# A change to a kernel

A Trainium2 kernel in raw Bass. Each change is traced through the code before it is run; then its result is given, and at the end why.

## The inputs

From the reference program:

~~~python
D_MODEL = 1024
BATCH = 1
SEQ = 2048
DEPTH = 1
DEC_BATCH = 1
DEC_SEQ = 64
PAST_LEN = 512
CHUNK = 64
QBLOCK = 128
HEAD_DIM = 64
N_HEADS = (D_MODEL // 2) // HEAD_DIM
N_KV_HEADS = 2
IDX_HEADS = 8
IDX_DIM = 32
TOPK_MAX = 256
MEM_TOKENS = 256
MEM_HEADS = 4
MEM_WIDTH = MEM_HEADS * HEAD_DIM
POOL_WIDTH = D_MODEL // 4
POOL_GROUPS = 4
POOL_WINDOWS = (2, 4, 8, 16)
POOL_HIST = 15
ATTN_WIDTH = N_HEADS * HEAD_DIM
MIX_WIDTH = POOL_WIDTH + ATTN_WIDTH + MEM_WIDTH
D_FF = 2816
CONV_W = 3
ROPE_THETA = 500000.0
ROT_DIM = HEAD_DIM // 4
IDX_ROT_DIM = IDX_DIM // 4
EPS = 1e-6
SPLITS = (POOL_WIDTH, N_HEADS * HEAD_DIM, N_KV_HEADS * HEAD_DIM, N_KV_HEADS * HEAD_DIM,
          IDX_HEADS * IDX_DIM, IDX_DIM, IDX_HEADS, MEM_WIDTH)
IN_WIDTH = sum(SPLITS)
kernel_name = "hybrid_pool_dsa_memory_streaming_step"
~~~

The reference program's inputs, by name, type and shape:

~~~text
x_prompt: float32 [1, 2048, 1024]
x_sample: float32 [1, 64, 1024]
mem_prompt: float32 [1, 256, 1024]
cache_k: float32 [1, 1, 512, 2, 64]
cache_v: float32 [1, 1, 512, 2, 64]
cache_kidx: float32 [1, 1, 512, 32]
cache_mem_k: float32 [1, 1, 256, 4, 64]
cache_mem_v: float32 [1, 1, 256, 4, 64]
state_pool: float32 [1, 1, 15, 256]
state_ffn_conv: float32 [1, 1, 2, 5632]
norm1: float32 [1, 1024]
w_in: float32 [1, 1024, 1576]
q_norm: float32 [1, 64]
k_norm: float32 [1, 64]
pool_w: float32 [1, 4, 64, 64]
pool_scale: float32 [1, 256]
mem_norm: float32 [1, 1024]
w_mem_k: float32 [1, 1024, 256]
w_mem_v: float32 [1, 1024, 256]
mem_q_norm: float32 [1, 64]
mem_k_norm: float32 [1, 64]
w_out: float32 [1, 1024, 1024]
norm2: float32 [1, 1024]
w_up: float32 [1, 1024, 5632]
conv_w: float32 [1, 3, 5632]
conv_b: float32 [1, 5632]
w_down: float32 [1, 2816, 1024]
~~~

## The kernel

This version passes the check below. Parts that the changes do not touch are left out, as marked.

~~~python
import numpy as np
from contextlib import ExitStack
import concourse.bass as bass
import concourse.mybir as mybir
from concourse.alu_op_type import AluOpType as ALU
F32, F32R, I32 = mybir.dt.float32, mybir.dt.float32r, mybir.dt.int32
ACT = mybir.ActivationFunctionType
AX = mybir.AxisListType
P = 128
D, SEQ, TS, PAST = 1024, 2048, 64, 512
ROWS = SEQ + TS
KC = D // P
NB = SEQ // P
HD, NH, NKV = 64, 8, 2
GQ = NH // NKV
IH, ID = 8, 32
MT, MH = 256, 4
PW, PG, HIST = 256, 4, 15
WINDOWS = (2, 4, 8, 16)
FF = 2816
FT = FF // P
CHUNK = 64
EPS = 1e-6
U0, Q0, K0, V0, QI0, KI0, WI0, QM0, INW = 0, 256, 768, 896, 1024, 1280, 1312, 1320, 1576
GROUPS = ((0, 512), (512, 1024), (1024, 1320), (1320, 1576))
LS = PAST + TS
TOPK_P, TOPK_S = min(256, SEQ // 4), min(256, LS // 4)
# ... lines 28 to 33 stand in the diff
        self.eng, self.sem, self.done = eng, sem, done
    def step(self, instruction):
        instruction.then_inc(self.sem, 1)
        self.done = self.done + 1
        self.eng.wait_ge(self.sem, self.done)
RSQRT_SEED = 1597463007.0
def rsqrt(dve, st, r, v, t, signal=None):
    st.step(dve.tensor_scalar(r.bitcast(I32), v.bitcast(I32), -0.5, RSQRT_SEED, ALU.mult, ALU.add))
    for i in range(4):
        st.step(dve.tensor_tensor(t, r, r, ALU.mult))
        st.step(dve.scalar_tensor_tensor(t, t, -0.5, v, ALU.mult, ALU.mult))
        last = dve.scalar_tensor_tensor(r, t, 1.5, r, ALU.add, ALU.mult)
        if i == 3 and signal is not None:
            last.then_inc(signal, 1)
# ... lines 48 to 53 left out
class Pool_:
    def __init__(self, nc, ctx, tag):
        self.nc, self.ctx, self.tag = nc, ctx, tag
    def sb(self, name, shape, dt=F32):
        return self.ctx.enter_context(self.nc.sbuf_tensor(f"{self.tag}_{name}", shape, dt))
    def ps(self, name, shape, dt=F32):
        return self.ctx.enter_context(self.nc.psum_tensor(f"{self.tag}_{name}", shape, dt))
    def sem(self, name):
        return self.ctx.enter_context(self.nc.semaphore(f"{self.tag}_{name}"))
def clear_semaphores(nc):
    with nc.Block() as block:
        @block.gpsimd
        def _(pool):
            used = sorted(nc.released_uncleared_semaphores)
            assert used == list(range(used[0], used[-1] + 1))
            pool.sem_clear(range(used[0], used[-1] + 1))
def phase_memory(nc, t, keep):
    with ExitStack() as ctx:
# ... lines 72 to 87 left out
        loaded, ident_ready, w_hi, w_lo = m.sem("loaded"), m.sem("ident"), m.sem("w_hi"), m.sem("w_lo")
        squares, xt, x_hi, x_lo, product = m.sem("squares"), m.sem("xt"), m.sem("x_hi"), m.sem("x_lo"), m.sem("product")
        rstd_ready, kv_out, stacked, turned, kept = m.sem("rstd"), m.sem("kv_out"), m.sem("stacked"), m.sem("turned"), m.sem("kept")
        dve_steps, pool_steps, stored = m.sem("dve"), m.sem("pool"), m.sem("stored")
        ident = keep["ident"]
# ... lines 93 to 95 left out
        def _(sp):
# ... lines 97 to 109 left out
            for dst, src in loads:
                sp.dma_start(dst, src, allow_slow_non_contiguous=len(dst.shape) == 2).then_inc(loaded, 16)
# ... lines 112 to 164 left out
        def _(dve):
# ... lines 166 to 179 left out
            for i in range(2):
                dve.wait_ge(product, i + 1)
                st.step(dve.tensor_scalar(kv[:, i, :], ps_kv[:, i, :], rs[:, i:i + 1], None, ALU.mult))
                keys = kv[:, i, 0:256].rearrange("p (h d) -> p h d", d=HD)
# ... lines 184 to 196 left out
            for g in range(7):
                dve.wait_ge(turned, g + 1)
                src = ps_t[:, g % 2, :].rearrange("p (s n) -> p s n", n=P)
# ... lines 200 to 209 left out
def split_rows(dve, st, out, x, n, signal=None):
    st.step(dve.tensor_copy(out[:, :, 0:n], x))
    last = dve.tensor_tensor(out[:, :, n:2 * n], x, out[:, :, 0:n].bitcast(F32), ALU.subtract)
    if signal is not None:
        last.then_inc(signal, 1)
def split_index(dve, st, out, x, key, signal=None):
    hi, lo = ((0, 2), (1, 3)) if key else ((0, 1), (2, 3))
    part = lambda n: out[:, :, ID * n:ID * n + ID]
    for n in hi:
        first = dve.tensor_copy(part(n), x)
    st.step(first)
    for n in lo:
        last = dve.tensor_tensor(part(n), x, part(hi[0]).bitcast(F32), ALU.subtract)
    if signal is not None:
        last.then_inc(signal, 1)
def phase_project(nc, t, keep):
    with ExitStack() as ctx:
# ... lines 227 to 237 left out
        sT = m.sb("sT", [P, NSLOT, P], F32R)
# ... lines 239 to 243 left out
        band, band0, band_old = m.sb("band", [P, PG, P]), m.sb("band0", [P, PG, P]), m.sb("band_old", [P, PG, P])
# ... lines 245 to 253 left out
        heads_ready, turned, read_act, read_dve = m.sem("heads_ready"), m.sem("turned"), m.sem("read_act"), m.sem("read_dve")
        stored = [m.sem("stored0"), m.sem("stored1")]
        cleared, turned_stored, dve_steps, old_ready, pool_out = m.sem("cleared"), m.sem("turned_stored"), m.sem("dve"), m.sem("old_ready"), m.sem("pool_out")
        ident = keep["ident"]
# ... lines 258 to 344 left out
        def _(pool):
            pool.memset(pool_w[:, :, :], 0.0).then_inc(cleared, 1)
            pool.memset(u_old_s[:, :], 0.0).then_inc(cleared, 1)
            def load(n, u, T, i, first=False):
# ... lines 349 to 356 left out
                else:
                    src = t["rope_table"][PAST:LS]
# ... lines 359 to 366 left out
        def _(act):
# ... lines 368 to 388 left out
            def place(n, u, T, i):
                act.wait_ge(turned_stored, 32 * n)
                for g in (0, 2, 4):
                    act.wait_ge(turned, N_T * n + g + 1)
                    src = ps_t[:, 0, :].rearrange("p (s n) -> p s n", n=P)[:, :, 0:T]
# ... lines 394 to 443 left out
        def _(dve):
# ... lines 445 to 452 left out
            for c in range(KC):
                dve.wait_ge(w_hi, c + 1)
                dve.scalar_tensor_tensor(wlo[:, c, :], wraw[:, c % 2, :], gain[:, c:c + 1], whi[:, c, :].bitcast(F32),
                                         ALU.mult, ALU.subtract).then_inc(w_lo, 1)
# ... lines 457 to 465 left out
            def rotate(x1, x2, both, cos, sin, w):
# ... lines 467 to 471 left out
                last = dve.tensor_tensor(both, a, b, ALU.add)
                st.step(last)
            def prepare(n, u, T, i):
                row = pr[0:T, u, :]
                heads = qn[0:T, u, :, :]
                dve.wait_ge(product_read, 4 * n + 4)
                if not (isinstance(n, int) and n < 2):
                    dve.wait_ge(stored[u], 16 * STORES * i)
# ... lines 480 to 493 left out
                qi = row[:, QI0:WI0].rearrange("p (h d) -> p h d", d=ID)
                rotate(qi[:, :, 0:4], qi[:, :, 4:8], qi[:, :, 0:8], rope[0:T, u, 32:40], rope[0:T, u, 40:48], 8)
                w_at = keep["w8"][0:T, bass.ds(n, 1), :].rearrange("p n h -> p (n h)")
                dve.tensor_scalar(w_at, row[:, WI0:QM0], (IH * ID) ** -0.5, None, ALU.mult).then_inc(heads_ready, 1)
# ... lines 498 to 502 left out
            def place(n, u, T, i):
                dve.wait_ge(turned_stored, 32 * n)
                src = ps_t[:, 1, :].rearrange("p (s n) -> p s n", n=P)[:, :, 0:T]
                for g in (1, 3, 5):
                    k = min(4, NSLOT - 4 * g)
                    dve.wait_ge(turned, N_T * n + g + 1)
                    dve.tensor_copy(sT[:, 4 * g:4 * g + k, 0:T], src[:, 0:k, :]).then_inc(read_dve, 1)
                dve.wait_ge(turned, N_T * n + 8)
# ... lines 511 to 516 left out
def segments(width):
    count = -(-width // 512)
    size = -(-width // count)
    size += size % 2
    return [(a, min(a + size, width)) for a in range(0, width, size)]
class Rows:
    def __init__(self, n):
        self.n, self.sample = n, n == NB
        self.T = TS if self.sample else P
        self.S = LS if self.sample else P * (n + 1)
        self.segs = segments(self.S)
        self.tiles = [(a, min(a + P, self.S)) for a in range(0, self.S, P)]
        self.keep = TOPK_S if self.sample else (TOPK_P if self.S > TOPK_P else 0)
        self.groups = [self.tiles[a:a + 4] for a in range(0, len(self.tiles), 4)]
        self.at = SEQ if self.sample else P * n
BLOCKS = [Rows(n) for n in range(NB + 1)]
def phase_attend(nc, t, keep):
    with ExitStack() as ctx:
# ... lines 535 to 549 stand in the diff
        rowsT = m.sb("rowsT", [P, 6, P])
# ... lines 551 to 563 stand in the diff
            segs_before.append(segs_before[-1] + len(b.segs))
            groups_before.append(groups_before[-1] + NH * len(b.groups) + 4)
        def group_index(b, h, g):
# ... lines 567 to 572 stand in the diff
            count = len(b.groups) if h < NH else 2
            for g in range(count):
                index = group_index(b, h, g)
                if index % 2 != e:
                    continue
                eng.wait_ge(turned, index + 1)
                if h == 9:
                    tiles, dst = (4, 2)[g], rowsT[:, 4 * g:4 * g + (4, 2)[g], 0:b.T]
                    if b.n:
                        eng.wait_ge(stored, 16 * b.n)
                    pieces = [(P, dst, ps_p[:, e, 0:P * tiles])]
# ... lines 584 to 596 stand in the diff
                ins.then_inc(copied[e], 1)
        block = ctx.enter_context(nc.Block())
# ... lines 599 to 604 stand in the diff
            last = t["sT"][NB].rearrange("p (s w) -> p s w", w=P)
            sp.dma_start(keep["ksT"][:, :, PAST:LS].bitcast(F32), last[:, SLOT_K:SLOT_KI, 0:TS]).then_inc(keys_loaded, 16)
# ... lines 607 to 624 stand in the diff
                sp.dma_start(t["mixT"][PW:D, b.at:b.at + b.T].rearrange("(c p) n -> p c n", p=P), rowsT[:, :, 0:b.T]).then_inc(stored, 16)
                if b.n + 2 <= NB:
                    load(BLOCKS[b.n + 2])
            sp.wait_ge(stored, 16 * len(BLOCKS))
# ... lines 629 to 646 stand in the diff
                    s, h = pieces[i]
# ... lines 648 to 674 stand in the diff
                keys = keep["ksT"] if b.sample else kT
                for s, (lo, hi) in enumerate(b.segs):
                    n = logit_count(b, h, s)
                    if n >= 2:
                        pe.wait_ge(masked, n - 1)
# ... lines 680 to 686 stand in the diff
                if count > 1:
                    pe.wait_ge(copied[e], count - 1)
                for i, (src, width) in enumerate(pieces):
                    ins = pe.transpose(ps_p[0:width, e, P * i:P * i + T], src, ident[0:T, 0:T])
                ins.then_inc(turned, 1)
            def head_values(b, h):
                u, T = b.n % 2, b.T
# ... lines 694 to 703 stand in the diff
                    e, count = bank_reads(group_index(b, h, g))
                    pe.wait_ge(copied[e], count)
                    if g == 0 and h % GQ == 0:
                        pe.wait_ge(rows_ready, 3 * b.n + h // GQ)
                    for i, (lo, hi) in enumerate(groups[g]):
                        k = 4 * g + i
                        if h < NH:
                            values = (keep["vs"] if b.sample else v)[0:hi - lo, k, :]
                            slot, first, last = h % GQ, k == 0, k == len(b.tiles) - 1
                        else:
# ... lines 714 to 720 stand in the diff
                    if g + 1 < len(groups):
# ... lines 722 to 808 stand in the diff
                if h == NH:
                    dve.wait_ge(logits, first + 1)
                    for half in range(2):
                        ins = dve.tensor_reduce(neg[0:T, u, 8 + 2 * half:10 + 2 * half], ps_l[0:T, half, :].rearrange("p (h n) -> p h n", n=MT), AX.X, ALU.max)
                    ins.then_inc(masked, 1)
# ... lines 814 to 833 stand in the diff
                dve.wait_ge(pv_done, NHEADS * b.n + (GQ * (q + 1) if q < 2 else NHEADS))
                if q == 0 and b.n:
                    dve.wait_ge(turned, groups_before[b.n])
                st.step(dve.reciprocal(inv[0:T, u, 4 * q:4 * q + 4], sums[0:T, u, 4 * q:4 * q + 4]))
                src = ps_o[0:T, :].rearrange("p (h d) -> p h d", d=P)
                dst = rows[0:T, 256 * q:256 * q + 256].rearrange("p (h d) -> p h d", d=HD)
                scale = inv[0:T, u, 4 * q:4 * q + 4].unsqueeze(2).broadcast_to([T, 4, HD])
                if q < 2:
                    dve.tensor_tensor(dst, src[:, :, HD * q:HD * q + HD], scale, ALU.mult).then_inc(rows_ready, 1)
                    return
                for mh in range(MH):
# ... lines 845 to 863 stand in the diff
EDGES = [(a, min(a + P, HALF)) for a in range(0, HALF, P)]
def first(i):
    return isinstance(i, int) and i == 0
def iterations(eng, body, count, steps=None):
    start = steps.done if steps else 0
    body(0)
    per = steps.done - start if steps else 0
    with eng.Fori(1, count) as i:
        if steps:
            steps.done = start + i * per
        body(i)
    if steps:
        steps.done = start + count * per
def row_tiles(ch, starts):
    tiles = []
    cuts = sorted(set(starts) | ({PROMPT_1} if ch else set()) | {HALF})
    for lo, hi in zip(cuts[:-1], cuts[1:]):
        for a in range(lo, hi, P):
            w = min(P, hi - a)
            sample = ch == 1 and a >= PROMPT_1
            tiles.append((a, w, "sample" if sample else "prompt", a - PROMPT_1 if sample else HALF * ch + a))
    return tiles
def phase_mix(nc, t, ch, ident, ones, hT, nhi, nlo):
    with ExitStack() as ctx:
# ... lines 888 to 895 left out
        diag = m.sb("diag", [P, len(EDGES), P])
        ps_h, ps_n = m.ps("ps_h", [P, 2, NS, 512]), m.ps("ps_n", [P, 512])
        pair = lambda name: [m.sem(f"{name}{u}") for u in range(2)]
        mixed, mix_hi, mix_lo, gain_loaded = m.sem("mixed"), m.sem("mix_hi"), m.sem("mix_lo"), m.sem("gain_loaded")
        w_loaded, x_loaded, w_lo, product, kept, added = (pair(n) for n in ("w_loaded", "x_loaded", "w_lo", "product", "kept", "added"))
        summed, scaled, spread, normed, n_hi = (m.sem(n) for n in ("summed", "scaled", "spread", "normed", "n_hi"))
        pool_steps, dve_steps = m.sem("pool"), m.sem("dve")
        block = ctx.enter_context(nc.Block())
        @block.sync
        def _(sp):
# ... lines 906 to 908 left out
            def load(i):
                for u in range(2):
# ... lines 911 to 916 left out
                    for r, (_, w, kind, row) in enumerate(tiles):
                        sp.dma_start(xs[0:w, u, r, :], t[f"x_{kind}"][0, row:row + w, cols]).then_inc(x_loaded[u], 16)
            iterations(sp, load, KC // 2)
        @block.gpsimd
        def _(pool):
            def split(i):
                for u in range(2):
# ... lines 924 to 927 left out
                    pool.tensor_tensor(whi[:, u, :, :], wraw[:, u, :, :], one, ALU.mult).then_inc(pool_steps, 1)
                    pool.wait_ge(pool_steps, 2 * i + u + 1)
                    pool.tensor_tensor(wlo[:, u, :, :], wraw[:, u, :, :], whi[:, u, :, :].bitcast(F32), ALU.subtract).then_inc(w_lo[u], 1)
# ... lines 931 to 960 left out
        def _(act):
# ... lines 962 to 964 left out
            def keep(i):
                for u in range(2):
# ... lines 967 to 969 left out
                    src = ps_h[:, u, :, 0:SUB]
# ... lines 971 to 977 left out
        def _(dve):
# ... lines 979 to 984 left out
            def add(i):
# ... lines 986 to 993 left out
            full = HALF // P
# ... lines 995 to 1005 left out
            def low(c):
# ... lines 1007 to 1015 left out
def phase_feed(nc, t, ch, ident, ones, hT, nhi, nlo, conv, hist):
    with ExitStack() as ctx:
# ... lines 1018 to 1024 left out
        idle = m.sb("idle", [P, 2])
# ... lines 1026 to 1031 left out
        pool_steps, dve_steps, hist_moved = m.sem("pool"), m.sem("dve"), m.sem("hist_moved")
        y_turned, y_kept, stored = m.sem("y_turned"), m.sem("y_kept"), [m.sem("stored0"), m.sem("stored1")]
# ... lines 1034 to 1147 left out
        def _(dve):
# ... lines 1149 to 1181 left out
            def add(it):
                for j in range(KC * NS):
                    c, s = j // NS, j % NS
                    dve.wait_ge(partial[j % 2], it * (KC * NS // 2) + (j // 2 + 1))
                    at = hT[:, c, SUB * s:SUB * s + SUB]
# ... lines 1187 to 1191 left out
def load_conv(nc, t, ident, ones, conv, hist):
    with ExitStack() as ctx:
        m = Pool_(nc, ctx, "conv")
        FU = 2 * FT
        rows = m.sb("rows", [P, 2, P])
        before = m.sb("before", [2 * FU, P])
        ps = m.ps("ps", [P, 3, 512])
        loaded, turned, done = m.sem("loaded"), m.sem("turned"), m.sem("done")
# ... lines 1200 to 1209 left out
        def _(pe):
            pe.wait_ge(loaded, 64)
            for n in range(3):
                src = before[:, :] if n == 2 else rows[0:2 * FU, n, :]
                pe.transpose(ps[:, n, 0:2 * FU], src, ident[0:2 * FU, 0:2 * FU]).then_inc(turned, 1)
        @block.vector
        def _(dve):
            dve.wait_ge(turned, 3)
            for n in range(2):
                dve.tensor_copy(conv[:, 4 * n:4 * n + 4, :].rearrange("p j f -> p (j f)"), ps[:, n, 0:2 * FU]).then_inc(done, 1)
            dve.tensor_copy(hist[1][:, :, :].rearrange("p j f -> p (j f)"), ps[:, 2, 0:2 * FU]).then_inc(done, 1)
            dve.memset(hist[0][:, :, :], 0.0).then_inc(done, 1)
            dve.memset(ones[:, :], 1.0).then_inc(done, 1)
            dve.wait_ge(done, 5)
def store_conv(nc, t, ident, hist):
    with ExitStack() as ctx:
        m = Pool_(nc, ctx, "tail")
        FU = 2 * FT
        rows = m.sb("rows", [2 * FU, 2, P])
        ps = m.ps("ps", [2 * FU, 2, 512])
        turned, kept, stored = m.sem("turned"), m.sem("kept"), m.sem("stored")
        block = ctx.enter_context(nc.Block())
        @block.tensor
        def _(pe):
            for n in range(2):
                pe.transpose(ps[:, n, 0:P], hist[n][:, :, :].rearrange("p j f -> p (j f)"), ident[:, :]).then_inc(turned, 1)
        @block.vector
        def _(dve):
            dve.wait_ge(turned, 2)
            dve.tensor_copy(rows[:, :, :], ps[:, :, 0:P]).then_inc(kept, 1)
        @block.sync
        def _(sp):
            sp.wait_ge(kept, 1)
            for n, kind in enumerate(("prompt", "sample")):
                sp.dma_start(t[f"new_conv_{kind}"].rearrange("l b j (f p) -> (l b j f) p", p=P), rows[:, n, :]).then_inc(stored, 16)
            sp.wait_ge(stored, 32)
# ... lines 1246 to 1253 left out
def program(nc, t):
    t["sT"] = nc.dram_tensor("scratch_sT", (NB + 1, P, NSLOT * P), F32).ap()
    t["mixT"] = nc.dram_tensor("scratch_mixT", (D, ROWS), F32).ap()
    with ExitStack() as ctx:
        ident = ctx.enter_context(nc.sbuf_tensor("ident", [P, P], F32))
        with ExitStack() as attention:
            k = Pool_(nc, attention, "keep")
            keep = {
# ... lines 1262 to 1266 left out
                "w8": k.sb("w8", [P, NB + 1, IH]),
# ... lines 1268 to 1283 left out
        store_conv(nc, t, ident, hist)
def constants():
    f = np.float32
    pos = np.arange(SEQ, dtype=f)[:, None]
    table = []
    for half in (8, 4):
        inv = np.power(f(500000.0), -np.arange(half, dtype=f) / f(half)).astype(f)
        ang = (pos * inv[None]).astype(f).astype(np.float64)
        cos, sin = np.cos(ang).astype(f), np.sin(ang).astype(f)
        table += [cos, cos, -sin, sin]
    s, r = np.arange(P)[:, None], np.arange(P)[None, :]
    band, first, old = [], [], []
    for w in WINDOWS:
        inside = (s <= r) & (s > r - w)
# ... lines 1298 to 1304 stand in the diff
    from concourse.bass_utils import run_bass_kernel_spmd
    nc = bacc.Bacc("TRN2", target_bir_lowering=False, num_devices=1)
    arrays, t = {}, {}
    for name, a in list(inputs.items()) + list(constants().items()):
        a = np.ascontiguousarray(a)
        arrays[f"in_{name}"] = a
        t[name] = nc.dram_tensor(f"in_{name}", a.shape, mybir.dt.from_np(a.dtype), kind="ExternalInput").ap()
    for name, shape in OUTPUTS:
        t[name] = nc.dram_tensor(f"out_{name}", shape, F32, kind="ExternalOutput").ap()
    program(nc, t)
    r = run_bass_kernel_spmd(nc, [arrays], core_ids=[0])
    return tuple(r.results[0][f"out_{name}"] for name, _ in OUTPUTS)
~~~

## The check

Each version is built for the chip and then run in the instruction-level simulator with its race detector on. The run must end, and the outputs must be finite and agree with the reference within bounds. A version can fail by a data race, a semaphore race, a deadlock, NaN or inf, wrong values, a read of memory that it has not written, or a refusal by the build. The simulator fills memory that was never written with NaN and refuses most reads of bytes that still belong to an earlier tile.

## Change 1, to the kernel above

~~~diff
--- before.py
+++ after.py
@@ -28,6 +28,8 @@
 SLOT_Q, SLOT_QI, SLOT_QM, SLOT_K, SLOT_KI = 0, 8, 16, 20, 22
 NSLOT = 23
 MASKED = -1.0e30
+HALVINGS = 13
+FAR = 1.0e30
 UNSEEN, TAKEN, TAKEN_BELOW = -2.0e38, -3.0e38, -2.5e38
 class Steps:
     def __init__(self, eng, sem, done=0):
@@ -535,15 +537,22 @@
         m = Pool_(nc, ctx, "att")
         kT, kiT = m.sb("kT", [P, NKV, SEQ], F32R), m.sb("kiT", [P, SEQ], F32R)
         v = m.sb("v", [P, NB, NKV * HD])
-        qa = m.sb("qa", [P, 2, SLOT_K, P], F32R)
+        qi = m.sb("qi", [P, 2, IH, P], F32R)
+        qa = m.sb("qa", [P, 2, 12, P], F32R)
         qb = m.sb("qb", [P, 2, 12, P], F32R)
-        diag = m.sb("diag", [P, IH, P])
+        diag = m.sb("diag", [P, 2, IH, P])
         relu = m.sb("relu", [P, 3, 512])
-        scores, work = m.sb("scores", [P, SEQ]), m.sb("work", [P, SEQ])
+        scores, work = m.sb("scores", [P, 2, SEQ]), m.sb("work", [P, SEQ])
         mask = m.sb("mask", [P, 2, SEQ])
         probs = m.sb("probs", [P, 2, SEQ])
         pT = m.sb("pT", [P, 2, NB, P])
         top, idle = m.sb("top", [P, 8]), m.sb("idle", [P, 1])
+        mids, counts, steps = m.sb("mids", [P, HALVINGS + 1]), m.sb("counts", [P, HALVINGS + 1]), m.sb("steps", [P, HALVINGS])
+        halves, places = m.sb("halves", [P, HALVINGS]), m.sb("places", [P, 8])
+        far, low, spread, back = m.sb("far", [P, HALVINGS + 1]), m.sb("low", [P, 1]), m.sb("spread", [P, 1]), m.sb("back", [P, 1])
+        bound, above, place, kth = m.sb("bound", [P, 1]), m.sb("above", [P, 1]), m.sb("place", [P, 1]), m.sb("kth", [P, 1])
+        reached, split_tie, crowded = m.sb("reached", [P, 1]), m.sb("split_tie", [P, 1]), m.sb("crowded", [P, 1])
+        failed, failedT, failures = m.sb("failed", [P, 32]), m.sb("failedT", [P, 32]), m.sb("failures", [P, 1], I32)
         peaks, neg = m.sb("peaks", [P, 2, 4]), m.sb("neg", [P, 2, 12])
         sums, inv = m.sb("sums", [P, 2, 12]), m.sb("inv", [P, 2, 12])
         rows = m.sb("rows", [P, 768])
@@ -551,13 +560,14 @@
         ps_i, ps_s, ps_l = m.ps("ps_i", [P, 2, 512]), m.ps("ps_s", [P, 512]), m.ps("ps_l", [P, 2, 512])
         ps_p, ps_o = m.ps("ps_p", [P, 2, 512]), m.ps("ps_o", [P, 512])
         keys_loaded, q_loaded = m.sem("keys_loaded"), [m.sem("q_loaded0"), m.sem("q_loaded1")]
+        qi_loaded = [m.sem("qi_loaded0"), m.sem("qi_loaded1")]
         diag_ready, raw_scores, relu_ready = m.sem("diag_ready"), m.sem("raw_scores"), m.sem("relu_ready")
         seg_summed, seg_kept, scores_taken = m.sem("seg_summed"), m.sem("seg_kept"), m.sem("scores_taken")
         logits, masked, neg_ready, exp_done = m.sem("logits"), m.sem("masked"), m.sem("neg_ready"), m.sem("exp_done")
         turned, copied, pv_done, rows_ready = m.sem("turned"), [m.sem("copied_act"), m.sem("copied_dve")], m.sem("pv_done"), m.sem("rows_ready")
-        stored, dve_steps = m.sem("stored"), m.sem("dve")
+        stored, dve_steps, general_steps = m.sem("stored"), m.sem("dve"), m.sem("general")
         ident = keep["ident"]
-        KEY_LOADS, Q_LOADS = 7, 5
+        KEY_LOADS, Q_LOADS = 9, 6
         NHEADS = NH + 1
         segs_before, groups_before = [0], [0]
         for b in BLOCKS:
@@ -567,6 +577,18 @@
             return groups_before[b.n] + (h * len(b.groups) + g if h <= NH else NH * len(b.groups) + 2 + g)
         def bank_reads(index):
             return index % 2, index // 2 + 1
+        def last_group(seq):
+            b, h = BLOCKS[seq // NHEADS], seq % NHEADS
+            return group_index(b, h, (len(b.groups) if h < NH else 2) - 1)
+        def slots():
+            for b in BLOCKS:
+                for h in range(NHEADS):
+                    yield b, h, (b, h + 1) if h + 1 < NHEADS else (None if b.sample else (BLOCKS[b.n + 1], 0))
+        def ahead(b, by):
+            return BLOCKS[b.n + by] if b.n + by <= NB else None
+        def eighth(b, part):
+            total = IH * len(b.segs)
+            return range(total * part // 8, total * (part + 1) // 8)
         def logit_count(b, h, s):
             return NH * segs_before[b.n] + b.n + h * len(b.segs) + s
         def copy_groups(eng, e, b, h):
@@ -584,13 +606,13 @@
                 else:
                     seq = NHEADS * b.n + h
                     if seq >= 2:
-                        eng.wait_ge(pv_done, seq - 1 if h else seq)
+                        eng.wait_ge(pv_done, seq - 1)
                     tiles = b.groups[g] if h < NH else [(0, P)] * 4
                     full = sum(hi - lo == P for lo, hi in tiles)
-                    pieces = [(P, pT[:, h % 2, 4 * g:4 * g + full, 0:b.T], ps_p[:, e, 0:P * full])] if full else []
+                    pieces = [(P, pT[:, seq % 2, 4 * g:4 * g + full, 0:b.T], ps_p[:, e, 0:P * full])] if full else []
                     if full < len(tiles):
                         w = tiles[-1][1] - tiles[-1][0]
-                        pieces.append((w, pT[0:w, h % 2, 4 * g + full:4 * g + full + 1, 0:b.T], ps_p[0:w, e, P * full:P * full + P]))
+                        pieces.append((w, pT[0:w, seq % 2, 4 * g + full:4 * g + full + 1, 0:b.T], ps_p[0:w, e, P * full:P * full + P]))
                 for w, dst, src in pieces:
                     src = src.rearrange("p (s n) -> p s n", n=P)[:, :, 0:b.T]
                     ins = eng.activation(dst, src, ACT.Copy) if e == 0 else eng.tensor_copy(dst, src)
@@ -599,6 +621,8 @@
         @block.sync
         def _(sp):
             sT = t["sT"].rearrange("n p (s w) -> s p n w", w=P)
+            for n in range(2):
+                sp.dma_start(qi[:, n, :, :].bitcast(F32), t["sT"][n].rearrange("p (s w) -> p s w", w=P)[:, SLOT_QI:SLOT_QI + IH, :]).then_inc(qi_loaded[n], 16)
             for j in range(NKV):
                 sp.dma_start(kT[:, j, :].rearrange("p (n w) -> p n w", w=P).bitcast(F32), sT[SLOT_K + j, :, 0:NB]).then_inc(keys_loaded, 16)
             sp.dma_start(kiT[:, :].rearrange("p (n w) -> p n w", w=P).bitcast(F32), sT[SLOT_KI, :, 0:NB]).then_inc(keys_loaded, 16)
@@ -607,18 +631,31 @@
             sp.dma_start(keep["kisT"][:, PAST:LS].bitcast(F32), last[:, SLOT_KI, 0:TS]).then_inc(keys_loaded, 16)
             sp.dma_start(v[:, :, :], t["new_v_prompt"].rearrange("l b (n p) h d -> p (l b n) (h d)", p=P)).then_inc(keys_loaded, 16)
             sp.dma_start(keep["vs"][0:TS, 4, :], t["new_v_sample"].rearrange("l b s h d -> (l b s) (h d)")).then_inc(keys_loaded, 16)
+            sp.dma_start(halves[:, :], t["halves"]).then_inc(keys_loaded, 16)
+            sp.dma_start(places[:, :], t["places"]).then_inc(keys_loaded, 16)
+            def load_index(n):
+                if n > NB:
+                    return
+                b, u = BLOCKS[n], n % 2
+                if n >= 2:
+                    sp.wait_ge(seg_summed, segs_before[n - 1])
+                src = t["sT"][n].rearrange("p (s w) -> p s w", w=P)
+                sp.dma_start(qi[:, u, :, 0:b.T].bitcast(F32), src[:, SLOT_QI:SLOT_QI + IH, 0:b.T]).then_inc(qi_loaded[u], 16)
             def load(b):
                 u = b.n % 2
                 if b.n >= 2:
                     sp.wait_ge(pv_done, NHEADS * (b.n - 1))
                 src = t["sT"][b.n].rearrange("p (s w) -> p s w", w=P)
-                sp.dma_start(qa[:, u, :, 0:b.T].bitcast(F32), src[:, 0:SLOT_K, 0:b.T]).then_inc(q_loaded[u], 16)
-                for lo, hi in ((0, HD), (HD, P)):
-                    for a, slot, count in ((0, SLOT_Q, 8), (8, SLOT_QM, 4)):
+                for a, slot, count in ((0, SLOT_Q, 8), (8, SLOT_QM, 4)):
+                    sp.dma_start(qa[:, u, a:a + count, 0:b.T].bitcast(F32), src[:, slot:slot + count, 0:b.T]).then_inc(q_loaded[u], 16)
+                    for lo, hi in ((0, HD), (HD, P)):
                         sp.dma_start(qb[lo:hi, u, a:a + count, 0:b.T].bitcast(F32), src[P - hi:P - lo, slot:slot + count, 0:b.T]).then_inc(q_loaded[u], 16)
             load(BLOCKS[0])
             load(BLOCKS[1])
+            load_index(2)
+            load_index(3)
             for b in BLOCKS:
+                load_index(b.n + 4)
                 for g in range(2):
                     e, count = bank_reads(group_index(b, 9, g))
                     sp.wait_ge(copied[e], count)
@@ -629,18 +666,19 @@
         @block.gpsimd
         def _(pool):
             for b in BLOCKS:
-                if b.n:
-                    pool.wait_ge(seg_summed, segs_before[b.n])
+                if b.n >= 2:
+                    pool.wait_ge(seg_summed, segs_before[b.n - 1])
                 for h in range(IH):
-                    ins = pool.tensor_scalar(diag[0:b.T, h, 0:b.T], ident[0:b.T, 0:b.T], keep["w8"][0:b.T, b.n, h:h + 1], None, ALU.mult)
+                    ins = pool.tensor_scalar(diag[0:b.T, b.n % 2, h, 0:b.T], ident[0:b.T, 0:b.T], keep["w8"][0:b.T, b.n, h:h + 1], None, ALU.mult)
                 ins.then_inc(diag_ready, 1)
         @block.tensor
         def _(pe):
-            def index_scores(b):
+            def index_scores(b, part):
                 u, T = b.n % 2, b.T
                 keys = keep["kisT"] if b.sample else kiT
-                pe.wait_ge(q_loaded[u], 16 * Q_LOADS * (b.n // 2 + 1))
-                pe.wait_ge(diag_ready, b.n + 1)
+                if part == 0:
+                    pe.wait_ge(qi_loaded[u], 16 * (b.n // 2 + 1))
+                    pe.wait_ge(diag_ready, b.n + 1)
                 pieces = [(s, h) for s in range(len(b.segs)) for h in range(IH)]
                 first = IH * segs_before[b.n]
                 def raw(i):
@@ -648,27 +686,31 @@
                     lo, hi = b.segs[s]
                     if first + i >= 2:
                         pe.wait_ge(relu_ready, first + i - 1)
-                    pe.matmul(ps_i[0:T, (first + i) % 2, 0:hi - lo], qa[:, u, SLOT_QI + h, 0:T], keys[:, lo:hi],
+                    pe.matmul(ps_i[0:T, (first + i) % 2, 0:hi - lo], qi[:, u, h, 0:T], keys[:, lo:hi],
                               start=True, stop=True).then_inc(raw_scores, 1)
-                raw(0)
-                for i, (s, h) in enumerate(pieces):
+                if part == 0:
+                    raw(0)
+                for i in eighth(b, part):
+                    s, h = pieces[i]
                     if i + 1 < len(pieces):
                         raw(i + 1)
                     lo, hi = b.segs[s]
                     if h == 0:
                         pe.wait_ge(seg_kept, segs_before[b.n] + s)
                     pe.wait_ge(relu_ready, first + i + 1)
-                    ins = pe.matmul(ps_s[0:T, 0:hi - lo], diag[0:T, h, 0:T], relu[0:T, (first + i) % 3, 0:hi - lo], start=(h == 0), stop=(h == IH - 1))
+                    ins = pe.matmul(ps_s[0:T, 0:hi - lo], diag[0:T, u, h, 0:T], relu[0:T, (first + i) % 3, 0:hi - lo], start=(h == 0), stop=(h == IH - 1))
                     if h == IH - 1:
                         ins.then_inc(seg_summed, 1)
             def head_logits(b, h):
                 u, T = b.n % 2, b.T
+                if h == 0:
+                    pe.wait_ge(q_loaded[u], 16 * Q_LOADS * (b.n // 2 + 1))
                 if h == NH:
                     pe.wait_ge(masked, logit_count(b, NH, 0))
                     for mh in range(MH):
                         out = ps_l[0:T, mh // 2, 256 * (mh % 2):256 * (mh % 2) + 256]
                         keys = keep["mkT"][:, 1 if b.sample else 0, mh, :]
-                        pe.matmul(out, qa[:, u, SLOT_QM + mh, 0:T], keys, start=True, stop=False)
+                        pe.matmul(out, qa[:, u, 8 + mh, 0:T], keys, start=True, stop=False)
                         ins = pe.matmul(out, qb[:, u, 8 + mh, 0:T], keys, start=False, stop=True)
                     ins.then_inc(logits, 1)
                     return
@@ -680,7 +722,7 @@
                     if h == 0 and s < 2 and b.n:
                         pe.wait_ge(exp_done, NHEADS * b.n)
                     out = ps_l[0:T, n % 2, 0:hi - lo]
-                    pe.matmul(out, qa[:, u, SLOT_Q + h, 0:T], keys[:, h // GQ, lo:hi], start=True, stop=False)
+                    pe.matmul(out, qa[:, u, h, 0:T], keys[:, h // GQ, lo:hi], start=True, stop=False)
                     pe.matmul(out, qb[:, u, h, 0:T], keys[:, h // GQ, lo:hi], start=False, stop=True).then_inc(logits, 1)
             def turn_group(index, pieces, T):
                 e, count = bank_reads(index)
@@ -694,10 +736,10 @@
                 seq = NHEADS * b.n + h
                 pe.wait_ge(exp_done, seq + 1)
                 if h < NH:
-                    groups, src = b.groups, probs[0:T, h % 2, :]
+                    groups, src = b.groups, probs[0:T, seq % 2, :]
                 else:
                     groups = [[(P * i, P * i + P) for i in range(4 * g, 4 * g + 4)] for g in range(2)]
-                    src = probs[0:T, h % 2, :]
+                    src = probs[0:T, seq % 2, :]
                 def turn(g):
                     turn_group(group_index(b, h, g), [(src[:, lo:hi], hi - lo) for lo, hi in groups[g]], T)
                 def multiply(g):
@@ -714,7 +756,7 @@
                             slot, tile = k // 2, k % 2
                             values = keep["mv"][:, 1 if b.sample else 0, tile, P * (slot // 2):P * (slot // 2) + P]
                             first, last = tile == 0, tile == 1
-                        ins = pe.matmul(ps_o[0:T, P * slot:P * slot + P], pT[0:hi - lo, h % 2, k, 0:T], values, start=first, stop=last)
+                        ins = pe.matmul(ps_o[0:T, P * slot:P * slot + P], pT[0:hi - lo, seq % 2, k, 0:T], values, start=first, stop=last)
                     return ins
                 turn(0)
                 for g in range(len(groups)):
@@ -722,87 +764,139 @@
                         turn(g + 1)
                     ins = multiply(g)
                 ins.then_inc(pv_done, 1)
-            pe.wait_ge(keys_loaded, 16 * KEY_LOADS)
-            index_scores(BLOCKS[0])
-            for b in BLOCKS:
-                if not b.sample:
-                    index_scores(BLOCKS[b.n + 1])
-                head_logits(b, 0)
-                for h in range(NHEADS):
-                    if h + 1 < NHEADS:
-                        head_logits(b, h + 1)
-                    head_values(b, h)
+            def rows_turned(b):
                 pe.wait_ge(rows_ready, 3 * b.n + 3)
                 for g, pieces in enumerate(((0, 1, 2, 3), (4, 5))):
                     turn_group(group_index(b, 9, g), [(rows[0:b.T, P * c:P * c + P], P) for c in pieces], b.T)
+            pe.wait_ge(keys_loaded, 16 * KEY_LOADS)
+            for b in BLOCKS[0:2]:
+                for part in range(8):
+                    index_scores(b, part)
+            head_logits(BLOCKS[0], 0)
+            for b, h, after in slots():
+                if after:
+                    head_logits(*after)
+                if h < 8 and ahead(b, 2):
+                    index_scores(ahead(b, 2), h)
+                if h == 0 and b.n:
+                    rows_turned(BLOCKS[b.n - 1])
+                head_values(b, h)
+            rows_turned(BLOCKS[NB])
         @block.scalar
         def _(act):
-            def index_relu(b):
-                first, T = IH * segs_before[b.n], b.T
-                for s, (lo, hi) in enumerate(b.segs):
-                    for h in range(IH):
-                        i = first + IH * s + h
-                        act.wait_ge(raw_scores, i + 1)
-                        act.activation(relu[0:T, i % 3, 0:hi - lo], ps_i[0:T, i % 2, 0:hi - lo], ACT.Relu).then_inc(relu_ready, 1)
-                    act.wait_ge(seg_summed, segs_before[b.n] + s + 1)
-                    if s == 0 and b.n:
-                        act.wait_ge(scores_taken, b.n)
-                    act.activation(scores[0:T, lo:hi], ps_s[0:T, 0:hi - lo], ACT.Copy).then_inc(seg_kept, 1)
+            def index_relu(b, part):
+                T = b.T
+                for piece in eighth(b, part):
+                    i, s = IH * segs_before[b.n] + piece, piece // IH
+                    lo, hi = b.segs[s]
+                    act.wait_ge(raw_scores, i + 1)
+                    act.activation(relu[0:T, i % 3, 0:hi - lo], ps_i[0:T, i % 2, 0:hi - lo], ACT.Relu).then_inc(relu_ready, 1)
+                    if piece % IH == IH - 1:
+                        act.wait_ge(seg_summed, segs_before[b.n] + s + 1)
+                        if s == 0 and b.n >= 2:
+                            act.wait_ge(scores_taken, b.n - 1)
+                        act.activation(scores[0:T, b.n % 2, lo:hi], ps_s[0:T, 0:hi - lo], ACT.Copy).then_inc(seg_kept, 1)
             def exponentials(b, h):
                 u, T = b.n % 2, b.T
                 act.wait_ge(neg_ready, NHEADS * b.n + h + 1)
+                seq = NHEADS * b.n + h
                 if h < NH:
-                    row = probs[0:T, h % 2, 0:b.S]
+                    row = probs[0:T, seq % 2, 0:b.S]
                     act.activation(row, row, ACT.Exp, bias=neg[0:T, u, h:h + 1], accum_out=sums[0:T, u, h:h + 1]).then_inc(exp_done, 1)
                     return
-                last = group_index(b, NH - 2, len(b.groups) - 1)
-                act.wait_ge(turned, last + 1)
+                act.wait_ge(turned, last_group(seq - 2) + 1)
                 for mh in range(MH):
-                    ins = act.activation(probs[0:T, h % 2, 256 * mh:256 * mh + 256], ps_l[0:T, mh // 2, 256 * (mh % 2):256 * (mh % 2) + 256],
+                    ins = act.activation(probs[0:T, seq % 2, 256 * mh:256 * mh + 256], ps_l[0:T, mh // 2, 256 * (mh % 2):256 * (mh % 2) + 256],
                                          ACT.Exp, bias=neg[0:T, u, 8 + mh:9 + mh], accum_out=sums[0:T, u, 8 + mh:9 + mh])
                 ins.then_inc(exp_done, 1)
-            index_relu(BLOCKS[0])
-            for b in BLOCKS:
-                if not b.sample:
-                    index_relu(BLOCKS[b.n + 1])
-                exponentials(b, 0)
-                for h in range(NHEADS):
-                    if h + 1 < NHEADS:
-                        exponentials(b, h + 1)
-                    copy_groups(act, 0, b, h)
-                copy_groups(act, 0, b, 9)
+            for b in BLOCKS[0:2]:
+                for part in range(8):
+                    index_relu(b, part)
+            exponentials(BLOCKS[0], 0)
+            for b, h, after in slots():
+                if h < 8 and ahead(b, 2):
+                    index_relu(ahead(b, 2), h)
+                if h == 0 and b.n:
+                    copy_groups(act, 0, BLOCKS[b.n - 1], 9)
+                copy_groups(act, 0, b, h)
+                if after:
+                    exponentials(*after)
+            copy_groups(act, 0, BLOCKS[NB], 9)
         @block.vector
         def _(dve):
             st = Steps(dve, dve_steps)
             def pick(b, part):
                 T, S = b.T, b.S
-                cur, at = work[0:T, 0:S], mask[0:T, b.n % 2, 0:S]
+                row, at, low_work = scores[0:T, b.n % 2, 0:S], mask[0:T, b.n % 2, 0:S], work[0:T, 0:S]
+                col = lambda x, i=0: x[0:T, i:i + 1]
                 if part == 0:
                     dve.wait_ge(seg_kept, segs_before[b.n + 1])
-                    if not b.keep:
+                if not b.keep:
+                    if part == 0:
                         st.step(dve.memset(at, 0.0))
                         dve.memset(mask[0:CHUNK, b.n % 2, S - CHUNK:S], MASKED).then_inc(scores_taken, 1)
                         dve.wait_ge(scores_taken, b.n + 1)
-                        return
+                    return
+                if part == 0:
+                    dve.memset(failed[:, :], 0.0)
+                    dve.memset(col(counts), 0.0)
+                    dve.tensor_reduce(col(low), row, AX.X, ALU.min)
+                    st.step(dve.tensor_reduce(col(mids), row, AX.X, ALU.max))
                     if not b.sample:
-                        st.step(dve.memset(scores[0:CHUNK, S - CHUNK:S], UNSEEN))
-                    st.step(dve.max(top[0:T, :], scores[0:T, 0:S]))
-                    dve.match_replace(cur, top[0:T, :], scores[0:T, 0:S], TAKEN).then_inc(scores_taken, 1)
+                        dve.memset(scores[0:CHUNK, b.n % 2, S - CHUNK:S], UNSEEN)
+                    st.step(dve.tensor_tensor(col(spread), col(mids), col(low), ALU.subtract))
+                    st.step(dve.tensor_scalar(steps[0:T, :], halves[0:T, :], col(spread), None, ALU.mult))
+                    st.step(dve.tensor_tensor(col(mids, 1), col(mids), col(steps), ALU.subtract))
+                elif part <= HALVINGS:
+                    r = part
+                    st.step(dve.tensor_scalar(low_work, row, col(mids, r), None, ALU.is_gt, ALU.add, accum_out=col(counts, r)))
+                    if r < HALVINGS:
+                        st.step(dve.tensor_scalar(col(back), col(counts, r), b.keep - 0.5, col(steps, r - 1), ALU.is_ge, ALU.mult))
+                        st.step(dve.scalar_tensor_tensor(col(mids, r + 1), col(back), col(steps, r), col(mids, r), ALU.subtract, ALU.add))
+                elif part == HALVINGS + 1:
+                    st.step(dve.tensor_scalar(far[0:T, :], counts[0:T, :], b.keep - 0.5, FAR, ALU.is_ge, ALU.mult))
+                    dve.tensor_tensor(mids[0:T, :], mids[0:T, :], far[0:T, :], ALU.add)
+                    st.step(dve.tensor_tensor(counts[0:T, :], counts[0:T, :], far[0:T, :], ALU.subtract))
+                    dve.tensor_reduce(col(above), counts[0:T, :], AX.X, ALU.max)
+                    st.step(dve.tensor_reduce(col(bound), mids[0:T, :], AX.X, ALU.min))
+                    st.step(dve.tensor_scalar(low_work, row, col(bound), -FAR, ALU.is_gt, ALU.mult))
+                elif part == HALVINGS + 2:
+                    st.step(dve.tensor_tensor(low_work, low_work, row, ALU.add))
+                    st.step(dve.max(top[0:T, :], low_work))
+                    st.step(dve.tensor_scalar(col(place), col(above), -1.0, b.keep - 1.0, ALU.mult, ALU.add))
+                    st.step(dve.scalar_tensor_tensor(far[0:T, 0:8], places[0:T, :], col(place), top[0:T, :], ALU.is_equal, ALU.mult))
+                    st.step(dve.tensor_reduce(col(kth), far[0:T, 0:8], AX.X, ALU.add))
+                else:
+                    st.step(dve.tensor_scalar(at, row, col(kth), MASKED, ALU.is_lt, ALU.mult))
+                    st.step(dve.tensor_scalar(far[0:T, 0:8], top[0:T, :], col(kth), None, ALU.is_ge))
+                    st.step(dve.tensor_reduce(col(reached), far[0:T, 0:8], AX.X, ALU.add))
+                    dve.tensor_scalar(col(crowded), col(reached), 8.0, None, ALU.is_ge)
+                    st.step(dve.tensor_scalar(col(split_tie), col(reached), col(place), 1.0, ALU.subtract, ALU.not_equal))
+                    st.step(dve.tensor_tensor(col(failed), col(crowded), col(split_tie), ALU.add))
+                    st.step(dve.transpose(failedT[:, :], failed[:, :]))
+                    with nc.allow_low_precision(reason="counts of rows"):
+                        st.step(dve.tensor_reduce(failures[:, :], failedT[:, :], AX.X, ALU.add))
+                    parts = [dve.value_load(failures[q:q + 1, 0:1], min_val=0, max_val=64) for q in range(0, P, 32)]
+                    total = dve.snap(parts[0] + parts[1] + parts[2] + parts[3])
+                    with dve.If(total > 0):
+                        take_largest(b)
+                    dve.memset(idle[:, :], 0.0).then_inc(scores_taken, 1)
                     dve.wait_ge(scores_taken, b.n + 1)
-                if not b.keep:
-                    return
-                total = b.keep // 8 - 1
-                rounds = total * (part + 1) // 8 - total * part // 8
-                if rounds:
-                    start = st.done
-                    with dve.Fori(0, rounds) as i:
-                        st.done = start + 2 * i
-                        st.step(dve.max(top[0:T, :], cur))
-                        dve.memset(idle[:, :], 0.0)
-                        st.step(dve.match_replace(cur, top[0:T, :], cur, TAKEN))
-                    st.done = start + 2 * rounds
-                if part == 7:
-                    st.step(dve.tensor_scalar(at, cur, TAKEN_BELOW, MASKED, ALU.is_ge, ALU.mult))
+            def take_largest(b):
+                T = b.T
+                row, at, cur = scores[0:T, b.n % 2, 0:b.S], mask[0:T, b.n % 2, 0:b.S], work[0:T, 0:b.S]
+                own = Steps(dve, general_steps)
+                own.step(dve.max(top[0:T, :], row))
+                own.step(dve.match_replace(cur, top[0:T, :], row, TAKEN))
+                rounds = b.keep // 8 - 1
+                with dve.Fori(0, rounds) as i:
+                    own.done = 2 + 2 * i
+                    own.step(dve.max(top[0:T, :], cur))
+                    dve.memset(idle[:, :], 0.0)
+                    own.step(dve.match_replace(cur, top[0:T, :], cur, TAKEN))
+                own.done = 2 + 2 * rounds
+                own.step(dve.tensor_scalar(at, cur, TAKEN_BELOW, MASKED, ALU.is_ge, ALU.mult))
+                dve.sem_clear(general_steps)
             def mask_logits(b, h):
                 u, T = b.n % 2, b.T
                 first = logit_count(b, h, 0)
@@ -814,20 +908,15 @@
                     dve.wait_ge(masked, first + 1)
                     dve.tensor_scalar(neg[0:T, u, 8:12], neg[0:T, u, 8:12], -1.0, None, ALU.mult).then_inc(neg_ready, 1)
                     return
-                if h >= 2 or b.n:
-                    if h >= 2:
-                        last = group_index(b, h - 2, len(b.groups) - 1)
-                    elif h == 0:
-                        last = group_index(BLOCKS[b.n - 1], 8, 1)
-                    else:
-                        last = group_index(BLOCKS[b.n - 1], 7, len(BLOCKS[b.n - 1].groups) - 1)
-                    dve.wait_ge(turned, last + 1)
+                seq = NHEADS * b.n + h
+                if seq >= 2:
+                    dve.wait_ge(turned, last_group(seq - 2) + 1)
                 for s, (lo, hi) in enumerate(b.segs):
                     dve.wait_ge(logits, first + s + 1)
-                    dve.tensor_tensor_reduce(probs[0:T, h % 2, lo:hi], ps_l[0:T, (first + s) % 2, 0:hi - lo], mask[0:T, u, lo:hi],
-                                             1.0, -3.0e38, ALU.add, ALU.max, peaks[0:T, h % 2, s:s + 1]).then_inc(masked, 1)
+                    dve.tensor_tensor_reduce(probs[0:T, seq % 2, lo:hi], ps_l[0:T, (first + s) % 2, 0:hi - lo], mask[0:T, u, lo:hi],
+                                             1.0, -3.0e38, ALU.add, ALU.max, peaks[0:T, seq % 2, s:s + 1]).then_inc(masked, 1)
                 dve.wait_ge(masked, first + len(b.segs))
-                st.step(dve.tensor_reduce(neg[0:T, u, h:h + 1], peaks[0:T, h % 2, 0:len(b.segs)], AX.X, ALU.max))
+                st.step(dve.tensor_reduce(neg[0:T, u, h:h + 1], peaks[0:T, seq % 2, 0:len(b.segs)], AX.X, ALU.max))
                 dve.tensor_scalar(neg[0:T, u, h:h + 1], neg[0:T, u, h:h + 1], -1.0, None, ALU.mult).then_inc(neg_ready, 1)
             def divide(b, q):
                 u, T = b.n % 2, b.T
@@ -845,19 +934,21 @@
                     o = HD * (mh % 2)
                     ins = dve.tensor_tensor(dst[:, mh], src[:, mh, o:o + HD], scale[:, mh], ALU.mult)
                 ins.then_inc(rows_ready, 1)
-            for part in range(8):
-                pick(BLOCKS[0], part)
-            for b in BLOCKS:
-                mask_logits(b, 0)
-                for h in range(NHEADS):
-                    if h + 1 < NHEADS:
-                        mask_logits(b, h + 1)
-                    if h < 8 and not b.sample:
-                        pick(BLOCKS[b.n + 1], h)
-                    copy_groups(dve, 1, b, h)
-                    if h in (3, 7, 8):
-                        divide(b, h // GQ)
-                copy_groups(dve, 1, b, 9)
+            pick(BLOCKS[0], 0)
+            mask_logits(BLOCKS[0], 0)
+            for b, h, after in slots():
+                if after:
+                    mask_logits(*after)
+                if h < 8 and not b.sample:
+                    pick(ahead(b, 1), 2 * h)
+                if h == 0 and b.n:
+                    copy_groups(dve, 1, BLOCKS[b.n - 1], 9)
+                copy_groups(dve, 1, b, h)
+                if h < 8 and not b.sample:
+                    pick(ahead(b, 1), 2 * h + 1)
+                if h in (3, 7, 8):
+                    divide(b, h // GQ)
+            copy_groups(dve, 1, BLOCKS[NB], 9)
 HALF = ROWS // 2
 NS, SUB = 3, HALF // 3
 PROMPT_1 = SEQ - HALF
@@ -1298,7 +1389,9 @@
         band.append(inside / f(w) - (s == r))
         first.append(inside / np.minimum(w, r + 1).astype(f) - (s == r))
         old.append(((s - P) > r - w)[96:] / f(w))
-    return {"rope_table": np.concatenate(table, 1).astype(f), "band": np.array(band, f), "band_first": np.array(first, f),
+    halves = np.broadcast_to(f(0.5) ** np.arange(1, HALVINGS + 1, dtype=f), (P, HALVINGS))
+    places = np.broadcast_to(np.arange(8, dtype=f), (P, 8))
+    return {"halves": halves.astype(f), "places": places.astype(f), "rope_table": np.concatenate(table, 1).astype(f), "band": np.array(band, f), "band_first": np.array(first, f),
             "band_old": np.array(old, f)}
 def kernel(**inputs):
     import concourse.bacc as bacc
~~~

### Trace

1. The diff, in order.
- Constants HALVINGS = 13 and FAR = 1.0e30.
- SBUF: qi [P,2,8,P] is split from qa (20 slots to 12). diag and scores are doubled. Small columns are added, plus failed and failedT [P,32] and failures (I32).
- Semaphores: qi_loaded pair and general_steps. KEY_LOADS goes 7 to 9, Q_LOADS 5 to 6.
- Helpers last_group, slots, ahead, eighth. The parity of probs, pT and peaks becomes seq % 2.
- SP: early qi loads, halves and places, load_index. Pool: diag by parity.
- PE and ACT: index scores run two blocks ahead, in eighths. rows_turned moves into the next block's slot 0.
- DVE: pick becomes a bisection in 16 parts with a fallback take_largest under dve.If. Constants gain two arrays.

2. Space. Per partition: qi 8192 B, qa falls from 20480 to 12288, diag adds 4096, scores adds 8192, and small columns add under 1 KiB. Growth is about 13 KiB. In att: kT 16384, kiT 8192, v 8192, qi 8192, qa 12288, qb 12288, diag 8192, relu 6144, scores 16384, work 8192, mask 16384, probs 16384, pT 16384, rows 3072, rowsT 3072 and about 1 KiB, near 160800 B. The keep arrays are partly left out, so the total cannot be formed. Known parts are ksT about 4608, kisT 2304, vs 2560, mkT 2·4·256·4 = 8192, mv 4096, w8 544 and ident 512, about 23 KiB. That is about 180 KiB of 208 KiB.

3. Load counts. keys_loaded: two kT, kiT, ksT, kisT, v and vs give 7; halves and places make 9, matching 16·9. q_loaded: each of two slot groups has one qa and two qb loads, 6. Does DVE read halves before it lands? pick(BLOCKS[0]) has keep 0, since S = 128 is not above 256; S = 256 also fails, so block 2 is first. By then DVE has waited on seg_kept, which follows PE's keys_loaded wait through ACT. That closes it.

4. qi slots. Blocks 0 and 1 load first; load_index(2) waits seg_summed ≥ segs_before[1], meaning block 0 is fully summed. Its raw matmuls precede that. qi_loaded[u] waits 16·(n//2+1): a later load on the same u is issued only after the previous block's matmuls, so counts do not mix. Does SP stall? load_index(4) needs block 2 summed, which PE does in block 0's slots. That requires qi_loaded for block 2 and q_loaded for block 0, both issued before. Then SP waits on rows copies of block 0 in block 1's slot 0. Before that slot, PE calls head_logits(1,0), already loaded. In slot (1,0), PE runs index_scores(3,0), loaded by load_index(3). Next, at b = 1, load_index(5) waits for block 3 summed, done by slot (1,7). load(BLOCKS[2]) was issued at b = 0 after pv_done 9, and is needed at slot (1,8). No cycle.

5. rowsT and ps_p. The group order issued on PE: index for h = 9 of block b comes before index for (b+1, 0). rows_turned(b−1) precedes head_values(b,0), and on ACT and DVE copy_groups(b−1, 9) precedes copy_groups(b,0). Order holds. In slot (b,0) PE's head_logits(b,1) needs masked; DVE does mask_logits(b,0) in slot (b−1,8), before divide(b−1,2). mask_logits(b,1) then precedes the copies. PE rows_turned waits rows_ready 3(b−1)+3, given by divide(b−1,2) in slot 8, which waits pv_done 9b, issued by PE in slot (b−1,8). Fine.

6. mask_logits(b,1) waits turned for seq−2 = (b−1,8), which PE issues in slot (b−1,8). exponentials(b,1) comes after copies in ACT. For h = 0 at b ≥ 1, the logits wait exp_done NHEADS·b, which is (b−1,8) done by ACT at the end of slot (b−1,7). PE's head_logits(b,0) in slot (b−1,8) is after. ps_l banks are protected.

7. Slot cycle check: ACT in slot (b,h) does index_relu, then copies needing turned from head_values(b,h), needing exp_done of seq, issued one slot earlier. In slot (0,0), PE head_logits(0,1) for s = 0 has n = 1. mask_logits(0,1) follows. PE index_scores(2,0) waits relu from ACT, which issues it in that slot. It waits seg_kept, produced by ACT. ACT's first store for block 2 waits scores_taken ≥ 1, from pick(0). For block 3 it waits scores_taken ≥ 2, raised by pick(1,0) in DVE slot (0,0). For block 4, in block 2's slots, it waits ≥ 3, raised by pick(2,15) in slot (1,7). All prior.

8. eighth: block 2 has S = 384, one segment, total 8, one piece per part. Sample block: S = 576, two segments, total 16. raw(i+1) at a part boundary issues one ahead; ACT consumes it in its next part, and ps_i has two banks. With part 0, raw(0) and raw(1) await relu_ready first+i−1; issued earlier. relu depth 3: relu i+3 overwrites i's slot after raw_scores i+4; raw(i+3) on PE follows diag matmul i+1, in order. Good.

9. probs WAR: mask_logits waits transposes of seq−2. pT: the copy waits pv_done seq−1, so seq−2 finished. rows overwritten by divide(b,0): waits turned ≥ groups_before[b], all of block b−1 including h = 9. PE emits that in slot (b,0). ps_o: PE's head_values(b,0) waits rows_ready 3b. Good.

10. pick arithmetic. mids0 = max; mids1 = max − spread/2. When count ≥ keep−0.5, mids moves up: back = step(r−1); next = back − step(r) + mid = mid + step(r), since step(r−1) = 2·step(r). Otherwise it moves down. far marks candidates with count ≥ keep; the bound is the smallest mid with count below keep, the above its count. low_work: entries above bound get −1e30, plus row, so dropped. max gives 8 below; place = keep−1−above; kth = top[place]. If place exceeds 7, kth = 0: does failure show? reached−1 ≠ place, since reached ≤ 8 gives at most 7, so failed. Correct. UNSEEN −2e38 stays finite; −2e38·0 is not formed. If place is in range, far has one nonzero. Top values of −1e30 and UNSEEN are finite.

11. Same-engine hazards in part 0: the memset of scores' unseen corner is unstepped after max and min reads; min has no wait of its own, but the stepped max follows it. Does the later row read see the memset? The spread step's wait only covers its own increment, yet engine completion in queue order covers it: the queue is strict FIFO. The passing form does likewise with one memset, of `idle`, then a stepped op. The spread reads low, written before the stepped mids. In part 14, the unstepped mids add is followed by the stepped counts; above likewise followed by stepped bound. crowded is followed by stepped split_tie. A full drain precedes each next op, per the Trainium skill on VectorE, and each increment sits on a later instruction.

12. Rows beyond T: failed [P,32] is memset fully, then column 0 for T rows. Transpose by 32×32 blocks leaves each block's column in row 32q; reduction over 32 gives counts. All written. Values 0 to 64 match value_load's bounds (crowded and split_tie each ≤1, 32 rows). Partition starts 0, 32, 64, 96 are legal. For T = 64 other rows are 0.

13. The If. Its body uses general_steps from 0 and ends with sem_clear. Before the clear, own.step has waited for the last increment on the same engine. Inside Fori, own.done = 2+2i: values 4, 6, matching; rounds = 31. After 64, the final step waits 65. The clear follows that wait on the only engine using it, so is ordered; a second entry starts at zero. dve_steps does not change in the branch, so the counts beyond agree on both paths. Does the value_load read a settled failures? The reduction was stepped.

14. failures is I32 from an fp32 reduction; allow_low_precision wraps it. AP scalars: tensor_scalar with scalar2 as col and scalar1 immediate, and is_gt with op1 = add and scalar2 None for accum_out. Here op1 serves as the reduction. The Trainium skill does not contradict it. The accumulator write is a second DVE instruction; the step increment should follow it.

15. scores slot reuse: take_largest reads scores before scores_taken. mask slot reuse: pick(b+1) part 15 writes parity (b+1)%2 in block b, where mask of b−1 was last read by its own mask_logits earlier on DVE. The block 0/1 memset is also ordered. failed parts reuse between blocks is in order.

16. diag: Pool waits seg_summed segs_before[n−1], block n−2 summed; PE waits diag_ready n+1. Ties: is_lt keeps everything ≥ kth; split ties go to the fallback. Closed. relu zeros may create many ties, but bisection failure only costs time.

17. Weighing: no fault traced. The riskiest new access is score slot reuse two blocks ahead, closed by `act.wait_ge(scores_taken, b.n - 1)`; residual risk lies in the accumulate form and in registers from repeated value_load. The forecast is a pass.

Verdict before the run: it passes the check (chance of passing: 70 in 100).

### Result

The version read memory that it had not written, or went out of bounds.

~~~text
RuntimeError: Attempt to read data for sbuf tensor att_mask (id: 70) accessed memory that's potentially conflicting with
  - proj_wraw (line 60, 
~~~

## Trying a fix

The message, cut after "line 60,", says that a read of `att_mask`, id 70, meets bytes still belonging to `proj_wraw`, to which line 60 refers. The mask of block 2 is never written. The vector loop calls `pick` with parts `2 * h` and `2 * h + 1` for h 0 to 7, so 0 to 15. With `HALVINGS = 13`, parts 1 to 13 bisect, 14 and 15 take the two `elif` branches, and the `else` that writes `at` needs part 16. Slot (1, 8) then runs `mask_logits` of block 2, reading 384 columns of a slot where block 0 wrote only 128. The change's `HALVINGS = 13` sets this off. All 17 stages must fit 16 calls before that read. A call in slot 8 would follow `mask_logits`; twelve halvings fit, and the array widths follow the constant.

~~~diff
--- before.py
+++ after.py
@@ -29,5 +29,5 @@
 NSLOT = 23
 MASKED = -1.0e30
-HALVINGS = 13
+HALVINGS = 12
 FAR = 1.0e30
 UNSEEN, TAKEN, TAKEN_BELOW = -2.0e38, -3.0e38, -2.5e38
~~~

Parts 1 to 12 bisect, 13 and 14 form the bound and `kth`, and 15 writes the mask and raises `scores_taken` in slot 7, before `mask_logits` of the next block. One halving fewer only sends more rows to `take_largest`, which selects exactly. `far` keeps 13 columns, enough for its 8. The new risk is code never reached so far: `value_load`, `dve.If`, the `sem_clear` and the fallback loop. Their counts trace cleanly, so a pass is more likely than not. Chance of passing: 72 in 100.

The patched version passed the check.

The run confirms that twelve halvings let the sixteen calls reach the mask write; the patched version was not run on a chip. The patch cures the fault and gives up one halving. "All 17 stages must fit 16 calls" is too strong: a third `pick` call at h = 7 would also precede the read. "Only sends more rows" is also false: one failed row makes `take_largest(b)` rework all T rows.

## Why change 1 failed

A numbered stage runs only if a call passes its number, and a buffer half reused by parity holds only the columns that earlier blocks wrote. Both rules come from the code. Before the change eight calls passed parts 0 to 7, `if part == 7` wrote the mask, and part 0 raised `scores_taken`.

On a chip. Stale bytes would enter the logits (not run). By the code `scores_taken` also stays at 2, so ACT's `act.wait_ge(scores_taken, b.n - 1)` for block 4, needing 3, never passes.

The trace in hindsight. Step 7 went wrong: "raised by pick(2,15) in slot (1,7)". With 13 halvings, part 15 equals `HALVINGS + 2`, which goes as far as `kth` and increments no `scores_taken`. Step 15 repeats it: "pick(b+1) part 15 writes parity (b+1)%2". Step 1 had already miscounted: it calls `pick` "a bisection in 16 parts". Step 10 worked through the arithmetic and steps 12 and 13 the final branch without setting part numbers beside `2 * h + 1`. Counting 1 + 13 + 1 + 1 + 1 = 17 against 16 calls would have shown it, as would asking who writes `mask` columns 128 to 383 for block 2.

Step 11 also rests on a false reason. The Trainium skill's Vector engine page says the DRAIN is not a data-visibility fence and does not make a same-engine read-after-write safe. What orders the listed pairs is the later stepped operation's wait, on a strictly first-in-first-out queue. In step 13, 31 rounds and 65 hold for keep 256; the sample block, with keep 144, has 17 rounds and ends at 37.

To carry over. When work is cut into numbered parts chosen by a constant, count the branches and compare with the part numbers that the calls actually pass, first and last. Check above all that the branch that writes the result and raises the semaphore is reached.
